# A change to a kernel

A Trainium2 kernel in raw Bass. Each change is traced through the code before it is run; then its result is given, and at the end why.

## The inputs

From the reference program:

~~~python
D_MODEL = 1024
BATCH = 1
SEQ = 256
DEPTH = 1
N_MEM = 256
HEAD_DIM = 64
FOX_HEADS = D_MODEL // HEAD_DIM
FOX_W = FOX_HEADS * HEAD_DIM
SB_HEADS = D_MODEL // HEAD_DIM
SB_W = SB_HEADS * HEAD_DIM
LRU_W = D_MODEL
LRU_BLOCKS = D_MODEL // HEAD_DIM
LRU_BW = LRU_W // LRU_BLOCKS
LRU_CONV = 4
LRU_C = 8.0
MEM_HEADS = 4
MEM_HD = D_MODEL // MEM_HEADS
MEM_W = MEM_HEADS * MEM_HD
N_BRANCH = 4
BRANCH_W = D_MODEL
D_FF = ((8 * D_MODEL // 3 + 255) // 256) * 256
FFN_CONV = 3
Q_BLOCK = 128
EPS = 1e-6
N_IN = 3 * FOX_W + FOX_HEADS + 2 * LRU_W + 3 * SB_W + MEM_W + N_BRANCH * D_MODEL
DEPTH_2 = 2
GRID_W = 64
CTX_LEN = 256
BRANCH_W_2 = 512
NA_HEADS = 8
NA_DH = BRANCH_W_2 // NA_HEADS
NA_WIN_R = 8
NA_WIN_C = 16
DA_HEADS = 4
DA_DH = 64
DA_VD = 2 * DA_DH
DA_QK = DA_HEADS * 2 * DA_DH
GM_GROUPS = 4
GM_CHUNK = 128
GM_GW = BRANCH_W_2 // GM_GROUPS
N_BRANCH_2 = 3
N_EXPERTS = 16
EC_CAPACITY = 2
EXPERT_FF = 1024
ROPE_THETA = 10000.0
ROPE_AXIS = DA_DH // 2
N_MOD = 6
def setup_inputs(seed=0):
    out = dict(first_inputs(seed))
    for name, value in second_inputs(seed + 1).items():
        if name != "x":
            out[name + "_2"] = value
    return out
def setup_inputs(seed=0):
    import zlib
    import numpy as np
    out = dict(_drawn_inputs(seed))
    spreads = {}
    factors = {'attn_norm_g': 5.416,
     'mem_norm_g': 8.0,
     'fox_q_norm_g': 8.0,
     'fox_k_norm_g': 8.0,
     'lru_conv_b': 4.619,
     'lru_b_a': 21.411,
     'lru_b_x': 8.0,
     'mem_q_norm_g': 8.0,
     'mem_k_norm_g': 8.0,
     'b_gate': 8.0,
     'ffn_norm_g': 4.198,
     'ffn_conv_b': 8.0,
     'g_norm1_2': 3.32,
     'g_norm2_2': 4.277,
     'na_rpb_2': 25.742,
     'da_lam_q1_2': 7.172,
     'da_lam_k1_2': 8.0,
     'da_lam_q2_2': 5.335,
     'da_lam_k2_2': 43.196,
     'da_subln_g_2': 25.078,
     'gm_ln_g_2': 5.86,
     'gm_ln_b_2': 8.0,
     'gm_b_s_2': 3.535}
    for name, (base, spread) in spreads.items():
        noise = np.random.default_rng([zlib.crc32(name.encode()), seed]).standard_normal(out[name].shape)
        drawn = base * np.exp(spread * noise) if base else spread * noise
        out[name] = jnp.asarray(drawn.astype(out[name].dtype))
    for name, factor in factors.items():
        out[name] = (out[name] * factor).astype(out[name].dtype)
    return out
~~~

## The kernel

This version passes the check below. Parts that the changes do not touch are left out, as marked.

~~~python
import math
from contextlib import ExitStack
import numpy as np
import concourse.bass as bass
from concourse import mybir
F32 = mybir.dt.float32
F32R = mybir.dt.float32r
ACT = mybir.ActivationFunctionType
ALU = mybir.AluOpType
AX = mybir.AxisListType
P = 128
D = 1024
DC = D // P
T = 256
TT = T // P
HD = 64
HEADS = D // HD
FF = 2816
FC = FF // P
LAYERS = 2
BW = 512
BC = BW // P
NA_HEADS = BW // HD
EXPERTS = 16
CAP = 2 * T // EXPERTS
# ... lines 26 to 30 left out
R = 6
LOAD_TURN = R * 2 // math.gcd(R, 2)
PIECE = 1024
WORDS = 2 * PIECE
AHEAD = 3
NB = 8
CREDIT = 4
WK_WORDS = 20736
TRI = 3 * P
# ... lines 40 to 48 stand in the diff
PAR1 = {}
_at = 0
for _name, _n in (("attn_g", DC), ("mem_g", DC), ("ffn_g", DC), ("fox_q_g", 1), ("fox_k_g", 1),
                  ("mem_q_g", 2), ("mem_k_g", 2), ("conv_w", 4 * DC), ("conv_b", DC), ("b_a", DC),
                  ("b_x", DC), ("lam", DC), ("b_gate", 4 * DC), ("ffn_w", 3 * FC), ("ffn_b", FC),
                  ("b_forget", 1), ("w_forget", DC * 16)):
    PAR1[_name] = (_at, _at + _n)
    _at += _n
# ... lines 57 to 59 left out
for _name, _n in (("g1", DC), ("g2", DC), ("subln", 1), ("b_s", 4), ("lam_q", 2),
                  ("lam_k", 2), ("w_router", DC * 32), ("g_final", DC)):
    PAR2[_name] = (_at, _at + _n)
    _at += _n
N_PAR2 = _at
N_PAR = max(N_PAR1, N_PAR2)
TILE = DC * 512
STREAM_WORDS = (6 + 4 + 6 + 6 + 16 + 2 + FC // 2) * TILE + FC * D \
    + LAYERS * ((12 + 8) * TILE + 3 * 2 * (TILE + BC * 512) + 2 * TILE)
# ... lines 69 to 72 left out
BLOCK = 4 * PIECE
EXPERT_BLOCKS = EXPERT_PIECES // 4
BLOCKS = EXPERTS * EXPERT_BLOCKS
EXPERTS_AT = []
# ... lines 77 to 82 left out
RAW = np.zeros(PIECES + 64, int)
# ... lines 84 to 87 left out
def _mark():
    at = 22 * 4
    def steps(part, slots, split):
        nonlocal at
        for slot in slots:
# ... lines 93 to 100 left out
    for layer in range(LAYERS):
# ... lines 102 to 107 left out
        EXPERTS_AT.append(at)
    assert at == PIECES
_mark()
def _block_places(layer):
# ... lines 112 to 123 stand in the diff
    name = BLOCK_AT[layer][b]
    return sum((l, i) < (layer, b) and BLOCK_AT[l][i] == name for l in range(layer + 1) for i in range(BLOCKS))
def halved_ahead_of(layer, b):
    return sum((l, i) < (layer, b) and halved(l, i) for l in range(layer + 1) for i in range(BLOCKS))
def held_by(layer, b):
    return max((i for i in range(b) if BLOCK_AT[layer][i] == BLOCK_AT[layer][b]), default=None)
SPLIT_AT = [p for p in range(PIECES) if RAW[p] == SPLIT]
SPLIT_NO = np.concatenate([[0], np.cumsum(RAW == SPLIT)])
GPS_LOW = np.zeros(PIECES + 64, bool)
def _mark_low():
# ... lines 134 to 136 left out
    for lo, hi in ((24, 40), (88, 152), *((block + l * layer + 12, block + l * layer + 32) for l in range(LAYERS)),
                   (block + 32, block + 35)):
        GPS_LOW[split[lo:hi]] = True
_mark_low()
class Cursor:
    def __init__(self, who):
# ... lines 143 to 148 left out
        self.turn = 0
# ... lines 150 to 165 left out
    def place(self, g):
        while len(self.places) <= g:
            b = self.ring[self.turn % len(self.ring)]
            self.places.append((b, self.uses[b]))
            self.uses[b] += 1
            self.turn += 1
        return self.places[g]
    def set_ring(self, banks):
# ... lines 174 to 176 left out
        self.ring, self.turn = list(banks), 0
    def next_bank(self):
        if self.g < len(self.places):
            return self.places[self.g]
        b = self.ring[self.turn % len(self.ring)]
# ... lines 182 to 194 left out
def span(i, n):
    return slice(i * n, i * n + n) if isinstance(i, int) else bass.ds(i * n, n)
def build(nc, a, out):
    ctx = ExitStack()
# ... lines 199 to 204 stand in the diff
            hi_place = place.enter_context(nc.sbuf_tensor("hi_place", [P, 2, WORDS], F32))
            A_place = place.enter_context(nc.sbuf_tensor("A_place", [P, 2, DC, 2 * T], F32))
            const = place.enter_context(nc.sbuf_tensor("const", [P, N_CONST], F32))
        ring_lo = ctx.enter_context(nc.sbuf_tensor("ring_lo", [P, R, WORDS], F32R))
        WKR = ctx.enter_context(nc.sbuf_tensor("WKR", [P, WK_WORDS], F32R))
        piece_hi = ctx.enter_context(nc.sbuf_tensor("piece_hi", [P, 4, PIECE], F32R))
        A = ctx.enter_context(nc.sbuf_tensor("A", [P, 2, DC, 2 * T], F32R))
        const_r = ctx.enter_context(nc.sbuf_tensor("const_r", [P, N_CONST], F32R))
        AH, AL = A[:, 0], A[:, 1]
        XT = sb("XT", [P, DC, 2 * T])
        par = sb("par", [P, N_PAR])
        MOD = sb("MOD", [P, LAYERS * MODC, 2])
        ada_par = sb("ada_par", [P, LAYERS * MODC + 2 * DC])
        CS = sb("CS", [P, DC, 32])
        gmod = sb("gmod", [P, DC, 2])
        small = sb("small", [P, 64])
        nvar = sb("nvar", [P, 4])
        idle = sb("idle", [P, 2])
        hvar = sb("hvar", [P, 4, 16])
        ps = ctx.enter_context(nc.psum_tensor("ps", [P, 8, 512], F32))
        def cst(name):
            lo, hi = CONSTS[name]
            return const[:, lo:hi]
        def p1(name, c=0, n=1):
            lo = PAR1[name][0] + c
            return par[:, lo:lo + n]
        def p2(name, c=0, n=1):
            lo = PAR2[name][0] + c
            return par[:, lo:lo + n]
        ident = cst("ident")
        ones = cst("ones")
        sb_eye = const_r[:, CONSTS["causal"][0]:CONSTS["causal"][0] + P]
        sb_mask = const_r[:, CONSTS["sb_mask"][0]:CONSTS["sb_mask"][1]]
        ROWS = const[:, CONSTS["causal"][0]:CONSTS["causal"][0] + 512]
# ... lines 239 to 248 left out
        landed = [sem(f"landed{s}") for s in range(R)]
# ... lines 250 to 254 left out
        block_landed = {name: sem(f"block_landed_{name}") for name in BLOCK_NAMES}
        second_half_landed = sem("second_half_landed")
        block_used = sem("block_used")
        stage_done = sem("stage_done")
        loads = sem("loads")
# ... lines 260 to 365 left out
        def split_hi(act, cur):
            no, slot, at = int(SPLIT_NO[cur.s]), cur.s // 2 % R, cur.s % 2 * PIECE
            act.wait_ge(landed[slot], cur.piece_use(cur.s, 1, 16, 2 * R))
# ... lines 369 to 374 left out
        def split_lo(eng, cur):
            no, slot, at = int(SPLIT_NO[cur.s]), cur.s // 2 % R, cur.s % 2 * PIECE
            eng.wait_ge(hi_done[no % 4], cur.split_use(cur.s, 1))
            to, of, hi = ring_lo[:, slot, at:at + PIECE], ring[:, slot, at:at + PIECE], f32(piece_hi[:, no % 4, :])
            if cur.who == "dve":
                nc.vector.tensor_tensor(to, of, hi, ALU.subtract).then_inc(lo_done[no % 4], 1)
            else:
                nc.gpsimd.tensor_tensor(to, of, hi, ALU.subtract).then_inc(lo_done[no % 4], 1)
# ... lines 383 to 389 left out
        def split_ahead(eng, cur):
            while True:
                while RAW[cur.s] and cur.s < PIECES:
                    cur.s += 1
                if cur.s >= [*EXPERTS_AT, PIECES][cur.base("moe") // EXPERTS] or SPLIT_NO[cur.s] >= SPLIT_NO[cur.p] + AHEAD or cur.s > cur.p + 2 * R - 2:
# ... lines 395 to 404 left out
        def next_piece(eng, cur, n=1):
# ... lines 406 to 413 left out
        def raw_piece(pe, cur):
            slot, at = cur.p // 2 % R, cur.p % 2 * PIECE
            assert RAW[cur.p]
            pe.wait_ge(landed[slot], 16 * (cur.p // (2 * R) + 1))
# ... lines 418 to 423 stand in the diff
                return A_place[:, 1].rearrange("p k t -> p (k t)")
            if name in ("near", "far"):
                return wk({"near": 8192, "far": 12288}[name], BLOCK)
            slot = 2 * int(name[4])
            return ring[:, slot:slot + 2, :].rearrange("p a w -> p (a w)")
        spare_const = const[:, CONSTS["swap"][0]:CONSTS["swap"][0] + WORDS]
        spare_context = XT[:, :, T:2 * T]
        def block_half(pe, layer, b, q, n):
            name = BLOCK_AT[layer][b]
# ... lines 433 to 436 left out
            if name == "spare" and q < 2:
                at = 2 * (2 * q + n)
                return spare_context[:, at:at + 2, :]
            place = spare_const if name == "spare" else block_place(name)
            at = (q - 2 if name == "spare" else q) * PIECE + n * 512
# ... lines 442 to 444 left out
        def piece_of(pe, cur):
            assert RAW[cur.p] == SPLIT
            j, slot, at = int(SPLIT_NO[cur.p]) % 4, cur.p // 2 % R, cur.p % 2 * PIECE
            pe.wait_ge(lo_done[j], cur.split_use(cur.p, 1))
            cur.p += 1
            return piece_hi[:, j, :], ring_lo[:, slot, at:at + PIECE]
        def three(out_, l, r, first, last):
            nc.tensor.matmul(out_, l[0], r[0], start=first, stop=False)
            nc.tensor.matmul(out_, l[0], r[1], start=False, stop=False)
            return nc.tensor.matmul(out_, l[1], r[0], start=False, stop=last)
        def idle_products(pe, n, out_):
            for _ in range(n):
                nc.tensor.matmul(out_, ident, const[:, 0:2 * P], start=True, stop=True)
        def idle_bank(pe, cur, n):
            b, used = cur.next_bank()
            if used:
                pe.wait_ge(bank_free[b], used)
            idle_products(pe, n, ps[:, b, 0:2 * P])
        def bank_parts(pe, cur, parts, turn=False):
            b = cur.bank()
            if cur.taken_before():
                pe.wait_ge(bank_free[b], cur.bank_use())
            for rows, at, n, pairs in parts:
                for k, (l, r) in enumerate(pairs):
                    if turn:
                        last = nc.tensor.transpose(ps[0:rows, b, at:at + n], l, r)
                    else:
                        last = nc.tensor.matmul(ps[0:rows, b, at:at + n], l, r,
                                                start=(k == 0), stop=(k == len(pairs) - 1))
            last.then_inc(bank_full[b], 1)
            cur.g += 1
        def read_bank(eng, cur, mine, op, piece=False):
# ... lines 477 to 485 left out
        def skip_fm(eng, cur, banks, kc=DC):
            for j in range(banks):
                read_bank(eng, cur, False, None, piece=(kc == DC or j % 2 == 1))
        def fm_banks(pe, cur, moving, n, banks, kc=DC, ready=None):
            for c in range(banks):
# ... lines 491 to 493 left out
                for k in range(kc):
                    block = c * kc + k
                    if block % 8 == 0:
                        hi, lo = piece_of(pe, cur)
# ... lines 498 to 500 left out
                    last = three(ps[:, b, 0:n], (hi[:, at], lo[:, at]), moving(k), k == 0, k == kc - 1)
# ... lines 502 to 507 left out
        def tm_piece(pe, cur, t0, tt, j):
            banks = [cur.bank(cur.g + m) for m in range(tt)]
            hi, lo = piece_of(pe, cur)
# ... lines 511 to 527 left out
        def copies(eng, who, cur, dst, banks, n, scale=1.0, func=None, tm=False, first=0, passed=0):
            if tm:
                next_piece(eng, cur, 3 - passed)
            for j in range(first, first + banks):
                def op(bank, j=j):
                    to, src = dst(j), bank[:, 0:n]
                    if len(to.shape) == 3:
                        src = src.rearrange("p (a t) -> p a t", a=to.shape[1])
# ... lines 536 to 540 left out
        def split_x_act(act, cur, groups):
            for src_, hi in groups:
                nc.scalar.activation(hi, src_, ACT.Copy).then_inc(x_hi, 1)
            cur.add("x", len(groups))
        def split_x_dve(dve, cur, groups):
            for n, (src_, hi, lo) in enumerate(groups):
                dve.wait_ge(x_hi, cur.base("x") + n + 1)
                nc.vector.tensor_tensor(lo, src_, f32(hi), ALU.subtract).then_inc(x_lo, 1)
# ... lines 549 to 576 left out
        def att_pe(pe, cur, at, also=lambda slot: None, idle_n=(0, 0)):
# ... lines 578 to 581 left out
            def scores(r):
# ... lines 583 to 587 left out
                for qt in range(2):
                    for a in range(2):
                        pairs = at["qk"](r, a, qt)
# ... lines 591 to 594 left out
            def turn(r, j):
# ... lines 596 to 646 left out
        def att_act(act, cur, steps, at, also=lambda slot: None):
# ... lines 648 to 651 left out
            def exps(r):
# ... lines 653 to 656 left out
                for a in range(2):
                    for qt in range(2):
                        src = t[:, a, qt, :] if at["bias"] else scores_of(r, nk)[:, a, qt, :]
# ... lines 660 to 663 left out
            def copy(r, j):
                act.wait_ge(att_turned, CREDIT + cbase + r * len(chunks) + j + 1)
                act.wait_ge(att_y, CREDIT + base + r)
                if nk > T:
                    dst, src = pt_all[:, chunks[j][0], :, :], ps[:, 4:6, :]
                    dst = dst.rearrange("p (b k) q -> p b (k q)", b=2)
                elif len(chunks[j]) == 2:
                    dst, src = pt_all[:, 0:2, 0:2, :].rearrange("p a k q -> p a (k q)"), ps[:, 4:6, :]
                else:
                    dst, src = pt_all[:, 0, 0:2, :].rearrange("p k q -> p (k q)"), ps[:, 4, :]
                nc.scalar.activation(dst, src, ACT.Copy).then_inc(att_copied, 1)
            def save(r):
                act.wait_ge(att_y, CREDIT + base + r + 1)
                dst, src = at["save"](r)
                nc.scalar.activation(dst, src, ACT.Copy).then_inc(att_saved, 1)
# ... lines 679 to 698 left out
        def att_dve(dve, cur, steps, at, also=lambda slot: None):
# ... lines 700 to 702 left out
            def maxima(r):
# ... lines 704 to 708 left out
                src = scores_of(r, nk)
                if at["bias"]:
                    dve.wait_ge(att_turned, CREDIT + cbase + (r + 1 - t_places(nk)) * nch)
                    at["bias"](r, src, steps, t_of(r, nk), read)
                    src = t_of(r, nk)
                nc.vector.tensor_reduce(nmax[r % 2], src, AX.X, ALU.max, negate=True).then_inc(att_nmax, 1)
# ... lines 715 to 765 left out
        CUM = wk(6400 + 6144 + 2048, 16, TRI)
# ... lines 767 to 778 left out
        def turn_in_read(eng, who, cur, tiles, col0, behind=None):
# ... lines 780 to 846 left out
        def main_norm_act(act, cur, steps, n, shift=None, split=True, streams=None):
# ... lines 848 to 863 left out
        def norm_low_dve(dve, cur, c, st, shift):
            tok = slice(st * T, (st + 1) * T)
            dve.wait_ge(x_hi, cur.base("x") + 1)
            if shift:
                nc.vector.scalar_tensor_tensor(AL[:, c, tok], HF[:, c, tok], shift(c, st), f32(AH[:, c, tok]),
                                               ALU.add, ALU.subtract).then_inc(x_lo, 1)
            else:
                nc.vector.tensor_tensor(AL[:, c, tok], HF[:, c, tok], f32(AH[:, c, tok]), ALU.subtract).then_inc(x_lo, 1)
            cur.add("x", 1)
        def main_norm_dve(dve, cur, steps, n, gain, shift=None, split=True, streams=None, between=lambda: None):
# ... lines 874 to 905 left out
        def norm_ready(pe, cur, n, streams=None):
# ... lines 907 to 911 left out
        def first_banks(pe, cur, moving, n, ready):
# ... lines 913 to 918 left out
            for k in range(DC):
                ready(k)
                at = slice(k * P, (k + 1) * P)
                for g, (hi, lo) in zip(gs, pieces):
                    last = three(ps[:, cur.bank(g), 0:n], (hi[:, at], lo[:, at]), moving(k), k == 0, k == DC - 1)
# ... lines 924 to 927 left out
        def head_norm(parts, chunks, width):
            at, placed = 0, []
            for j, (x, n, gain, post) in enumerate(parts):
                placed.append((x[:, :, 0:n], wk(2048 * j, chunks, n), slice(at, at + n // P), gain, post))
                at += n // P
# ... lines 933 to 939 stand in the diff
        def late_banks(cur, g, late):
            end = cur.g
            cur.g = g
            late()
            assert cur.g == g + TT
            return end
        def head_norm_pe(pe, cur, h, pieces=0, piece=lambda j: None, between=lambda: None, late=None):
# ... lines 947 to 965 left out
            for c in range(h["chunks"]):
# ... lines 967 to 970 left out
                else:
                    rows = lambda m: hvar[:, m, c * P // h["width"] * 2:c * P // h["width"] * 2 + 1].to_broadcast([P, P])
                bank_parts(pe, cur, [(P, m * P, P, [(rows(m), ident)]) for m in range(h["tiles"])], turn=True)
            cur.add("sq", len(h["parts"]))
            cur.add("r", 1)
        def head_norm_act(act, cur, steps, h, after_squares=lambda: None, ahead=lambda: None, between=lambda: None, late=None):
# ... lines 977 to 989 left out
        def qk_written(eng, cur, behind=0):
            for g in (cur.g - behind - 2, cur.g - behind - 1):
                eng.wait_ge(bank_free[cur.bank(g)], cur.bank_use(1, g))
        def head_norm_dve(dve, cur, steps, h, ahead=lambda: None, between=lambda: None, late=None):
# ... lines 994 to 1003 left out
            if h["width"] < P:
                steps(nc.vector.reciprocal(r, r))
                out = HEADS_OUT.rearrange("p m (e d) -> p (m e) d", e=HEADS)
                nc.vector.tensor_copy(out, hvar.rearrange("p m e -> p (m e)").unsqueeze(2).to_broadcast([P, 4 * HEADS, HD])).then_inc(norm_r, 1)
# ... lines 1008 to 1022 left out
        fox_norm = head_norm([(QT, T, lambda c: p1("fox_q_g"), HD ** -0.5), (KT, T, lambda c: p1("fox_k_g"), 1.0)],
                             DC, HD)
# ... lines 1025 to 1033 left out
        def v_pe(pe, cur, kv=0):
# ... lines 1035 to 1047 left out
        def v_read(eng, who, cur, h, passed=0):
            copies(eng, who, cur, lambda j: VT[:, j, h * 512:(h + 1) * 512], TT, 512, tm=True, passed=passed)
        def forget_pe(pe, cur):
            wf = p1("w_forget", 0, DC * 16).rearrange("p (k h) -> p k h", k=DC)
            bank_parts(pe, cur, [(16, 0, T, [(wf[:, k, :], HF[:, k, 0:T]) for k in range(DC)])])
# ... lines 1053 to 1063 left out
        def gates_dve(dve, steps):
            dve.wait_ge(fox_e, 1)
            steps(nc.vector.scalar_tensor_tensor(FG[0:16, 2, :], FG[0:16, 0, :], 0.0, FG[0:16, 1, :],
                                                 ALU.min, ALU.subtract))
            nc.vector.tensor_tensor_scan(FG[0:16, 0, :], FG[0:16, 3, :], FG[0:16, 2, :], 0.0, ALU.mult, ALU.add)\
                .then_inc(fox_cum, 1)
        def forget_pool(pool, cur):
            pool.wait_ge(fox_cum, 1)
# ... lines 1072 to 1084 stand in the diff
            return ps[:, 2 * (r % 2):2 * (r % 2) + 2, 0:TRI]
        fox_pt = wk(ATT_PT, 2, 512)[:, :, 0:TRI]
        later, earlier = slice(0, T), slice(T, TRI)
        def fox_pe(pe, cur, also):
# ... lines 1089 to 1097 left out
            def turn(r):
# ... lines 1099 to 1102 left out
                for a in range(2):
                    for at, block in ((0, 2), (1, 0), (2, 1)):
                        last = nc.tensor.transpose(ps[:, 4 + a, at * P:(at + 1) * P], t[:, a, block * P:(block + 1) * P], ident)
                last.then_inc(att_turned, 1)
            def product(r):
                pe.wait_ge(att_copied, CREDIT + r + 1)
                for k, rows, cols in ((0, slice(0, T), slice(0, T)), (1, slice(P, T), slice(T, TRI))):
# ... lines 1110 to 1117 left out
            for r in range(HEADS // 2):
                turn(r)
                also(2 * r + 1)
                product(r)
                if r + 1 < HEADS // 2:
                    also(2 * r + 2)
                if r + 2 < HEADS // 2:
                    scores(r + 2)
            fox_counts(cur)
        def fox_counts(cur):
            for kind in ("att", "att_c", "att_b"):
                cur.add(kind, HEADS // 2)
        def fox_act(act, cur, also):
# ... lines 1131 to 1140 left out
            for r in range(HEADS // 2):
                act.wait_ge(att_turned, CREDIT + r + 1)
                act.wait_ge(att_y, CREDIT + r)
                nc.scalar.activation(fox_pt, ps[:, 4:6, 0:TRI], ACT.Copy).then_inc(att_copied, 1)
# ... lines 1145 to 1152 left out
        def fox_dve(dve, cur, steps, also):
            def maxima(r):
# ... lines 1155 to 1158 left out
                nc.vector.tensor_tensor(t, fox_ps(r), CUM[:, 2 * r:2 * r + 2, :], ALU.subtract).then_inc(att_read, 1)
# ... lines 1160 to 1209 left out
        def sb_pe(pe, cur):
# ... lines 1211 to 1220 left out
            def turn(r):
# ... lines 1222 to 1249 left out
        def sb_act(act, cur, steps):
# ... lines 1251 to 1262 left out
            for r in range(SB_ROUNDS):
                act.wait_ge(sb_turned, CREDIT + r + 1)
                act.wait_ge(sb_y, CREDIT + r)
                nc.scalar.activation(SB_PT, ps[:, 4:6, 0:TRI], ACT.Copy).then_inc(sb_copied, 1)
# ... lines 1267 to 1272 left out
        def sb_dve(dve, cur, steps):
            flat = lambda x: x.rearrange("p a k -> p (a k)")
            nc.vector.tensor_copy(sb_eye, ident)
            nc.vector.tensor_copy(sb_mask, cst("sb_mask")).then_inc(sb_ready, 1)
# ... lines 1277 to 1325 left out
        def lru_pe(pe, cur):
            for i in range(24):
                sb_piece_pe(pe, cur, i)
                if i < DC:
                    if i == 0:
                        pe.wait_ge(loads, 16 * LOADS["lru_w"])
# ... lines 1332 to 1406 left out
        def merge_pe(pe, cur, branches, kc, n, ada=None):
# ... lines 1408 to 1428 left out
        def mix_lo_pool(pool, cur, n, chunks):
            for c in chunks:
                pool.wait_ge(mix_hi, cur.base("mix") + c + 1)
                nc.gpsimd.tensor_tensor(AL[:, c, 0:n], MIXT[:, c, 0:n], f32(AH[:, c, 0:n]), ALU.subtract).then_inc(mix_lo, 1)
# ... lines 1433 to 1456 left out
        def merge_dve(dve, cur, steps, branches, kc, n, y, ada=None):
# ... lines 1458 to 1467 left out
            for i in range(branches):
                dve.wait_ge(y_hi, cur.base("y") + 1 + i)
                nc.vector.tensor_tensor(yl, y[:, i, :, 0:n], f32(yh), ALU.subtract).then_inc(y_lo, 1)
# ... lines 1471 to 1500 left out
        def out_dve(dve, cur, n, gain=None):
# ... lines 1502 to 1520 left out
        def up_loop(eng, cur, tile_, steps=None, per=0):
# ... lines 1522 to 1573 left out
        def down_read(eng, cur, read, behind=None):
# ... lines 1575 to 1658 left out
        def wide_piece_pe(pe, cur, tt, part):
            hi, lo = piece_of(pe, cur)
# ... lines 1661 to 1675 left out
        def wide_piece_read(eng, who, cur, tt, i, dst):
# ... lines 1677 to 1680 left out
            for j in range(tt // 2):
                def op(bank, j=j):
                    to, src = dst[:, 2 * j:2 * j + 2, cols], bank.rearrange("p (m c) -> p m c", m=2)
# ... lines 1684 to 1693 left out
        def rope_dve(dve, cur, steps, i):
            x = qk3(i, T)[0][:, i % BC, 0:T]
            b, use = cur.bank(), cur.bank_use(1)
            read_bank(dve, cur, True, lambda bank: nc.vector.tensor_tensor(ROT, bank[:, 0:T], cst("sin"), ALU.mult))
            steps(nc.vector.tensor_tensor(x, x, cst("cos"), ALU.mult))
# ... lines 1699 to 1737 left out
                wide_piece_pe(pe, cur, tt, i % 2)
        def gated_read(eng, who, cur, i, tt):
            if i < 8:
                wide_piece_read(eng, who, cur, tt, i % 4, GV if i < 4 else GU)
# ... lines 1742 to 1748 stand in the diff
        def lam_start_dve(dve):
            nc.vector.tensor_tensor(lamp, p2("lam_q", 0, 2), p2("lam_k", 0, 2), ALU.mult).then_inc(lam_prod, 1)
        def lam_dve(dve, cur, steps, lam_init, g):
            dve.wait_ge(bank_free[cur.bank(g)], cur.bank_use(1, g))
            steps(nc.vector.tensor_tensor(nlam, small[:, 59:60], small[:, 58:59], ALU.subtract))
# ... lines 1754 to 1761 left out
        def gmlp_pe(pe, cur, tt, layer, lam_init):
# ... lines 1763 to 1770 left out
            pe.wait_ge(loads, 16 * LOADS["ln"][layer])
            for m in range(tt):
                pe.wait_ge(ln_done, cur.base("ln") + m + 1)
                bank_parts(pe, cur, [(P, g * P, P, [(GWS[:, g, :], GV[:, m, g * P:(g + 1) * P])]) for g in range(4)])
            for m in range(tt):
                g = cur.g - tt
                pe.wait_ge(bank_free[cur.bank(g)], cur.bank_use(1, g))
                bank_parts(pe, cur, [(P, c * P, P, [(GU[:, m, c * P:(c + 1) * P], ident)]) for c in range(BC)], turn=True)
# ... lines 1779 to 1790 left out
        def gmlp_dve(dve, cur, steps, tt, layer, lam_init):
# ... lines 1792 to 1797 left out
            def layer_norm():
                dve.wait_ge(ln_sd, layer + 1)
                steps(nc.vector.reciprocal(var, var))
                dve.wait_ge(loads, 16 * LOADS["ln"][layer])
# ... lines 1802 to 1930 left out
        def route_pool(pool, cur, st):
            for m in range(2 * st):
# ... lines 1933 to 1935 left out
                nc.gpsimd.tensor_tensor(h2_low(st)[:, m, :], H2[m], f32(H2_HI[:, m, :]), ALU.subtract).then_inc(h2_lo, 1)
# ... lines 1937 to 1941 left out
        def route_dve(dve, cur, steps, st, ada):
# ... lines 1943 to 1988 left out
            slots = cst("slots").unsqueeze(1).to_broadcast([P, EXPERTS, CAP])
# ... lines 1990 to 2160 left out
        def scatter_dve(dve, cur, st, layer, behind=lambda c: None):
# ... lines 2162 to 2174 left out
        NORMS = 3 + 2 * LAYERS
        def turn_out_pe(pe, cur, h):
            pe.wait_ge(gained, 4 * (h + 1))
            for m in range(TT):
                bank_parts(pe, cur, [(P, c * P, P, [(GAINED[:, 4 * h + c, m * P:(m + 1) * P], ident)])
                                     for c in range(4)], turn=True)
# ... lines 2181 to 2183 left out
        def final_dve(dve, cur):
# ... lines 2185 to 2188 left out
            scatter_dve(dve, cur, 1, LAYERS - 1, behind)
# ... lines 2190 to 2203 left out
        def final_act(act, cur, steps):
# ... lines 2205 to 2210 left out
            act.wait_ge(bank_free[cur.bank(g + 2)], cur.bank_use(1, g + 2))
            nc.scalar.activation(nvar[:, 0:TT], nvar[:, 0:TT], ACT.Sqrt).then_inc(norm_sd, 1)
            act.wait_ge(rstd_ready, NORMS)
            for h, at in enumerate((g, g + 3)):
# ... lines 2215 to 2222 stand in the diff
        ended = []
        OUT_DONE = [17, 24]
        @block.sync
        def _(sp):
            def load(t, j):
                sp.dma_start(ring[:, j, :], a["stream"][one(t)].rearrange("a p w -> (a p) w")).then_inc(landed[j], 16)
            sp.dma_start(const[:, 0:P], a["const"][:, 0:P]).then_inc(first_loads, 16)
            sp.dma_start(XIN_TM[:, 0:2, :], a["x"].rearrange("a (m p) d -> p (a m) d", p=P)).then_inc(first_loads, 16)
            sp.dma_start(XIN_TM[:, 2:4, :], a["mem"].rearrange("a (m p) d -> p (a m) d", p=P)).then_inc(first_loads, 16)
            sp.dma_start(const[:, P:], a["const"][:, P:]).then_inc(const_load, 16)
            for j in range(R):
                load(j, j)
            def one_load(t):
                q = 2 * (t - R) + 1
                sp.wait_ge(piece_used[q % 4], q // 4 + 1)
                load(t, t % R)
            def run(t, end):
                turns = (end - t) // LOAD_TURN
                with sp.Fori(0, turns) as i:
                    for j in range(LOAD_TURN):
                        q = 2 * (t + j - R) + 1
                        sp.wait_ge(piece_used[q % 4], i * (LOAD_TURN // 2) + (q // 4 + 1))
                        load(i * LOAD_TURN + (t + j), (t + j) % R)
                for u in range(t + turns * LOAD_TURN, end):
                    one_load(u)
            def wait_block_used(layer, b):
                done = EXPERTS * layer + b // EXPERT_BLOCKS
                part = b % EXPERT_BLOCKS // 2
                if b % 2 == 0:
                    sp.wait_ge(block_used, 3 * done + part + 1)
                else:
                    sp.wait_ge((moe_h, moe_g, moe_y)[part], done + 1)
            def wait_ring_used(layer, name):
                for slot in (2 * int(name[4]), 2 * int(name[4]) + 1):
                    held = EXPERTS_AT[layer] // 2 - 1
                    held -= (held - slot) % R
                    q = 2 * held + 1
                    sp.wait_ge(piece_used[q % 4], q // 4 + 1)
            def load_block(layer, b):
                name = BLOCK_AT[layer][b]
                words = a["blocks"][layer, b]
                if name == "spare":
                    sp.dma_start(spare_context, words[:, 0:WORDS].rearrange("p (k t) -> p k t", k=DC)).then_inc(block_landed[name], 16)
                    sp.dma_start(spare_const, words[:, WORDS:BLOCK]).then_inc(second_half_landed, 16)
                elif halved(layer, b):
                    sp.dma_start(block_place(name)[:, 0:WORDS], words[:, 0:WORDS]).then_inc(block_landed[name], 16)
                    sp.dma_start(block_place(name)[:, WORDS:BLOCK], words[:, WORDS:BLOCK]).then_inc(second_half_landed, 16)
                else:
                    sp.dma_start(block_place(name), words).then_inc(block_landed[name], 16)
            def first_blocks(layer, order):
                for b in order:
                    name = BLOCK_AT[layer][b]
                    if name == "hi":
                        sp.wait_ge(stage_done, 4 * OUT_DONE[layer])
                    if name == "near":
                        sp.wait_ge(h2_lo, (4, 6)[layer])
                    if name[:4] == "ring":
                        wait_ring_used(layer, name)
                    load_block(layer, b)
            def blocks(layer, at):
# ... lines 2283 to 2300 stand in the diff
            sp.wait_ge(rows_dve, 2)
            sp.dma_start(rows[:, 1, :], OUT[:, 1, :]).then_inc(stored, 16)
            sp.wait_ge(stored, 32)
        @block.tensor
        def _(pe):
# ... lines 2306 to 2346 left out
            pe.wait_ge(loads, 16 * LOADS["ctx"])
# ... lines 2348 to 2497 left out
        def _(dve):
# ... lines 2499 to 2539 left out
            dve.wait_ge(loads, 16 * LOADS["par"][0])
            gmod_dve(dve, steps, "g1", 1)
            barrier(dve, cur)
            for layer in range(LAYERS):
# ... lines 2544 to 2549 left out
                dve.wait_ge(loads, 16 * LOADS["nab"][layer])
# ... lines 2551 to 2580 left out
                if layer == LAYERS - 1:
                    final_dve(dve, cur)
                else:
                    scatter_dve(dve, cur, n // T, layer)
                    split_ahead(dve, cur)
                    dve.wait_ge(loads, 16 * LOADS["par"][layer + 1])
# ... lines 2587 to 2591 left out
        def _(pool):
# ... lines 2593 to 2598 left out
            pool.dma_start(par[:, 0:N_PAR1], a["par1"]).then_inc(loads, 16)
            pool.wait_ge(loads, 16 * LOADS["start"])
# ... lines 2601 to 2607 left out
            pool.dma_start(LW, a["lru_w"]).then_inc(loads, 16)
            pool.wait_ge(loads, 16 * LOADS["lru_w"])
# ... lines 2610 to 2613 left out
            lows(pool, cur)
            mix_lo_pool(pool, cur, T, range(DC))
            pool.dma_start(CTX_TM, a["ctx"].rearrange("a (m p) d -> p (a m) d", p=P)).then_inc(loads, 16)
            squares_pool(pool, cur, steps, SQ_OUT, T)
# ... lines 2618 to 2627 stand in the diff
                pool.dma_start(NAB.rearrange("p a b c t -> p (a b c t)"), a["na_bias"][layer]).then_inc(loads, 16)
                barrier(pool, cur)
                lows(pool, cur)
                pool.wait_ge(loads, 16 * (n_loads + 1))
                barrier(pool, cur)
                pool.dma_start(GWS, a["w_s"][layer]).then_inc(loads, 16)
                pool.dma_start(GLN[:, 0, :], a["ln_g"][layer].partition_broadcast(P)).then_inc(loads, 16)
                pool.dma_start(GLN[:, 1, :], a["ln_b"][layer].partition_broadcast(P)).then_inc(loads, 16)
                lows(pool, cur)
                pool.wait_ge(loads, 16 * (n_loads + 4))
# ... lines 2638 to 2650 left out
                n_loads += 4
                if layer < LAYERS - 1:
                    pool.dma_start(par[:, 0:N_PAR2], a["par2"][layer + 1]).then_inc(loads, 16)
                    n_loads += 1
                    pool.wait_ge(loads, 16 * n_loads)
                squares_pool(pool, cur, steps, SQ_BACK, n)
                if layer < LAYERS - 1:
# ... lines 2658 to 2663 left out
def _stream(x):
    parts = []
    blocks = np.zeros((LAYERS, BLOCKS, P, BLOCK), np.float32)
    def put(w):
        parts.append(w.reshape(P, -1))
    def tm(w, lo, hi):
        w = _rows(w)
        for c in range(lo, hi, 512):
            put(w[:, :, c:c + 512])
    def fm(w, lo, hi):
        w = _rows(w)[:, :, lo:hi]
# ... lines 2675 to 2707 left out
    for l in range(LAYERS):
# ... lines 2709 to 2724 left out
        for e in range(EXPERTS):
            for i, name in enumerate(("w_e1_2", "w_e3_2", "w_e2_2")):
                w = _rows(x[name][l, e]).reshape(P, 2, BLOCK)
                for h in range(2):
                    blocks[l, EXPERT_BLOCKS * e + 2 * i + h] = w[:, h]
    assert sum(w.shape[1] for w in parts) == STREAM_WORDS, (sum(w.shape[1] for w in parts), STREAM_WORDS)
    stream = np.zeros((N_SLOTS, P, WORDS), np.float32)
# ... lines 2732 to 2736 left out
            at, w = at + n, w[:, n:]
    return stream, blocks
def _constants():
    i = np.arange(P)
# ... lines 2741 to 2748 stand in the diff
    c["sb_mask"] = np.concatenate([np.zeros((P, P)), strict, np.full((P, 1), -NEG), strict, np.zeros((P, 1))], axis=1)
    start = np.zeros((P, 2, SB))
    start[:, :, [T - 1, TRI]] = 1.0
    c["sb_start"] = start
    f = i % 64
    inv = (np.float32(10000.0) ** (-np.arange(0, 32, 2, dtype=np.float32) / np.float32(32))).astype(np.float32)
    place = np.where((f < 32)[:, None], (t // GRID)[None, :], (t % GRID)[None, :]).astype(np.float32)
    ang = place * inv[f % 16][:, None]
    c["cos"], c["sin"] = np.cos(ang), np.sin(ang)
    swap = np.zeros((P, P))
    for p in range(P):
        first = p % 32 < 16
# ... lines 2761 to 2770 stand in the diff
    return const
def _params(table, values, n):
    par = np.zeros((P, n), np.float32)
    for name, (lo, hi) in table.items():
        v = values[name]
        par[:v.shape[0], lo:hi] = v.reshape(v.shape[0], -1)
    return par
def _layout(x):
    const = _constants()
# ... lines 2780 to 2782 left out
    par1 = dict(attn_g=_chunks(x["attn_norm_g"][0]), mem_g=_chunks(x["mem_norm_g"][0]),
# ... lines 2784 to 2789 left out
                b_forget=x["b_forget"][0].reshape(16, 1), w_forget=_rows(w_in[:, 3 * D:3 * D + HEADS]))
    lru_w = np.zeros((P, 2, DC, P), np.float32)
    for g, name in enumerate(("lru_w_a", "lru_w_x")):
        for b in range(16):
            o = 64 * (b % 2)
            lru_w[o:o + 64, g, b // 2, o:o + 64] = x[name][0, b]
    both = np.stack([_chunks(x["c_2"][0]), _chunks(x["c_ctx_2"])], axis=2)
    par2 = []
    q = np.arange(T)
# ... lines 2799 to 2802 left out
    na = np.full((LAYERS, P, 8, 2, T), NEG, np.float32)
    for l in range(LAYERS):
# ... lines 2805 to 2812 left out
    stream, blocks = _stream(x)
    return {
        "stream": stream, "blocks": blocks, "x": x["x"], "mem": x["mem"], "ctx": x["ctx_2"], "const": const,
        "ada_par": np.concatenate([_chunks(b) for b in x["b_ada_2"]] + [both.reshape(P, 2 * DC)], axis=1),
        "par1": _params(PAR1, par1, N_PAR1), "par2": np.stack(par2), "lru_w": lru_w,
        "na_bias": na.reshape(LAYERS, P, -1), "w_s": np.ascontiguousarray(x["gm_w_s_2"].transpose(0, 3, 1, 2)),
        "ln_g": x["gm_ln_g_2"], "ln_b": x["gm_ln_b_2"],
    }
# ... lines 2821 to 2827 stand in the diff
        arrays[f"in_{name}"] = v
        aps[name] = nc.dram_tensor(f"in_{name}", v.shape, mybir.dt.from_np(v.dtype), kind="ExternalInput").ap()
    aps["cum_scratch"] = nc.dram_tensor("cum_scratch", (HEADS, T), F32).ap()
    out = nc.dram_tensor("out_0", (1, T, D), F32, kind="ExternalOutput").ap()
# ... lines 2832 to 2834 left out
~~~

## The check

Each version is built for the chip and then run in the instruction-level simulator with its race detector on. The run must end, and the outputs must be finite and agree with the reference within bounds. A version can fail by a data race, a semaphore race, a deadlock, NaN or inf, wrong values, a read of memory that it has not written, or a refusal by the build. The simulator fills memory that was never written with NaN and refuses most reads of bytes that still belong to an earlier tile.

## Change 1, to the kernel above

~~~diff
--- before.py
+++ after.py
@@ -40,9 +40,9 @@
 SB = TRI + 2
 CONSTS = {}
 _at = 0
-for _name, _n in (("ident", P), ("tri", P), ("ones", P), ("swap", P), ("causal", 2 * P),
+for _name, _n in (("ident", P), ("ones", 2), ("swap", P), ("causal", 2 * P),
                   ("sb_mask", SB), ("sb_start", 2 * SB), ("cos", T), ("sin", T),
-                  ("slots", CAP), ("head_sum", DC * 16)):
+                  ("slots", CAP), ("head_sum", 2)):
     CONSTS[_name] = (_at, _at + _n)
     _at += _n
 N_CONST = _at
@@ -112,12 +112,12 @@
     oldest = EXPERTS_AT[layer] // 2 % R
     pairs = [f"ring{((oldest + 1) // 2 + j) % 3}" for j in range(3)]
     if layer == 0:
-        once, turn = ["hi", "far", *pairs, "near"], ["hi", "far", *pairs]
+        once, turn = ["extra", "hi", "far", "near", *pairs], ["extra", "hi", "far", *pairs]
     else:
-        once, turn = [*pairs, "hi", "far", "near", "a1", "spare"], [*pairs, "hi", "far", "a1"]
+        once, turn = ["extra", *pairs, "hi", "near", "far", "a1", "spare"], ["extra", *pairs, "hi", "far", "a1"]
     return once + [turn[i % len(turn)] for i in range(BLOCKS - len(once))]
 BLOCK_AT = [_block_places(layer) for layer in range(LAYERS)]
-BLOCK_NAMES = ("hi", "far", "near", "a1", "spare", "ring0", "ring1", "ring2")
+BLOCK_NAMES = ("extra", "hi", "far", "near", "a1", "spare", "ring0", "ring1", "ring2")
 def halved(layer, b):
     return b == BLOCKS - 1 or BLOCK_AT[layer][b] == "spare"
 def transfers_into(layer, b):
@@ -199,6 +199,7 @@
     with ctx:
         sb = lambda name, shape: ctx.enter_context(nc.sbuf_tensor(name, shape, F32))
         sem = lambda name: ctx.enter_context(nc.semaphore(name))
+        extra = sb("extra", [P, BLOCK])
         with ExitStack() as place:
             ring = place.enter_context(nc.sbuf_tensor("ring", [P, R, WORDS], F32))
             WK = place.enter_context(nc.sbuf_tensor("WK", [P, WK_WORDS], F32))
@@ -418,6 +419,8 @@
             cur.p += 1
             return ring[:, slot, at:at + PIECE]
         def block_place(name):
+            if name == "extra":
+                return extra[:, :]
             if name == "hi":
                 return hi_place[:, :, :].rearrange("p a w -> p (a w)")
             if name == "a1":
@@ -933,7 +936,7 @@
             return dict(parts=placed, tiles=at, chunks=chunks, width=width, cols=2 * max(chunks * P // width, 1) if width >= P else HEADS)
         def head_sums(h, c):
             if h["width"] < P:
-                return cst("head_sum")[:, 18 * c:18 * c + 2], 2 * c, True, True
+                return cst("head_sum"), 2 * c, True, True
             head = c * P // h["width"]
             return ones[:, 0:2], 2 * head, c * P % h["width"] == 0, (c + 1) * P % h["width"] == 0
         ROWS_AHEAD = NB - TT
@@ -1072,13 +1075,14 @@
             pool.dma_start(a["cum_scratch"], FG[0:16, 0, :]).then_inc(loads, 16)
             pool.wait_ge(loads, 16 * LOADS["cum_out"])
             src = a["cum_scratch"].rearrange("h t -> (h t)").partition_broadcast(P).rearrange("p (h t) -> p h t", h=HEADS)
-            pool.dma_start(CUM[:, :, 0:T], src).then_inc(loads, 16)
-            pool.dma_start(CUM[:, :, T:TRI], src[:, :, 0:P]).then_inc(loads, 16)
+            for h in range(0, HEADS, 4):
+                pool.dma_start(CUM[:, h:h + 4, 0:T], src[:, h:h + 4, :]).then_inc(loads, 16)
             pool.wait_ge(loads, 16 * LOADS["cum_in"])
-            mask = cst("causal").unsqueeze(1).to_broadcast([P, 4, 2 * P])
+            mask = cst("causal")[:, 0:P].unsqueeze(1).to_broadcast([P, 4, P])
             for h in range(0, HEADS, 4):
-                c = CUM[:, h:h + 4, P:TRI]
-                nc.gpsimd.tensor_tensor(c, c, mask, ALU.subtract)
+                c = CUM[:, h:h + 4, :]
+                nc.gpsimd.tensor_tensor(c[:, :, T:TRI], c[:, :, 0:P], mask, ALU.subtract)
+                nc.gpsimd.tensor_tensor(c[:, :, P:T], c[:, :, P:T], mask, ALU.subtract)
         def fox_t(r):
             return wk((0, 1024, 4096, 5120)[r % 4], 2, TRI)
         def fox_ps(r):
@@ -1742,7 +1746,7 @@
         lamp = small[:, 56:58]
         def lam_pe(pe, cur):
             pe.wait_ge(lam_prod, cur.base("lam") * 2 + 1)
-            bank_parts(pe, cur, [(P, 0, 2, [(ones, lamp)])])
+            bank_parts(pe, cur, [(P, 0, 2, [(ones[:, 0:1].to_broadcast([P, P]), lamp)])])
             cur.add("lam", 1)
         def lam_act(act, cur):
             read_bank(act, cur, True, lambda bank: nc.scalar.activation(small[:, 58:60], bank[:, 0:2], ACT.Exp))
@@ -2215,8 +2219,8 @@
                 act.wait_ge(bank_full[cur.bank(at)], cur.bank_use(1, at))
                 nc.scalar.activation(OUT[:, 0, h * 512:(h + 1) * 512], ps[:, cur.bank(at), :], ACT.Copy,
                                      scale=nvar[:, 0:1]).then_inc(rows_act, 1)
-        LOADS = {"start": 1, "cum_out": 2, "cum_in": 4, "lru_w": 5, "ctx": 6}
-        LOADS["par"] = [7 + 5 * l for l in range(LAYERS)]
+        LOADS = {"start": 1, "cum_out": 2, "cum_in": 6, "lru_w": 7, "ctx": 8}
+        LOADS["par"] = [9 + 5 * l for l in range(LAYERS)]
         LOADS["nab"] = [LOADS["par"][l] + 1 for l in range(LAYERS)]
         LOADS["ln"] = [LOADS["par"][l] + 4 for l in range(LAYERS)]
         block = ctx.enter_context(nc.Block())
@@ -2283,18 +2287,23 @@
                 for b in range(at, BLOCKS):
                     wait_block_used(layer, held_by(layer, b))
                     load_block(layer, b)
-            run(R, EXPERTS_AT[0] // 2 - 10)
-            first_blocks(0, [0, 1])
+            run(R, EXPERTS_AT[0] // 2 - 20)
+            load_block(0, 0)
+            run(EXPERTS_AT[0] // 2 - 20, EXPERTS_AT[0] // 2 - 10)
+            first_blocks(0, [1, 2])
             run(EXPERTS_AT[0] // 2 - 10, EXPERTS_AT[0] // 2)
-            first_blocks(0, [5, 2, 3, 4])
-            blocks(0, 6)
+            first_blocks(0, [3, 4, 5, 6])
+            blocks(0, 7)
             for t in range(EXPERTS_AT[0] // 2, EXPERTS_AT[0] // 2 + R):
                 name = f"ring{t % R // 2}"
                 wait_block_used(0, max(b for b in range(BLOCKS) if BLOCK_AT[0][b] == name))
                 one_load(t)
-            run(EXPERTS_AT[0] // 2 + R, EXPERTS_AT[1] // 2)
-            first_blocks(1, [0, 1, 2, 3, 4, 6, 7, 5])
-            blocks(1, 8)
+            run(EXPERTS_AT[0] // 2 + R, EXPERTS_AT[0] // 2 + 3 * R)
+            wait_block_used(0, max(b for b in range(BLOCKS) if BLOCK_AT[0][b] == "extra"))
+            load_block(1, 0)
+            run(EXPERTS_AT[0] // 2 + 3 * R, EXPERTS_AT[1] // 2)
+            first_blocks(1, [1, 2, 3, 4, 6, 7, 8, 5])
+            blocks(1, 9)
             rows = out.rearrange("a (m p) d -> p (a m) d", p=P)
             sp.wait_ge(rows_act, 2)
             sp.dma_start(rows[:, 0, :], OUT[:, 0, :]).then_inc(stored, 16)
@@ -2618,10 +2627,10 @@
             barrier(pool, cur)
             barrier(pool, cur)
             pool.dma_start(par[:, 0:N_PAR2], a["par2"][0]).then_inc(loads, 16)
-            pool.wait_ge(loads, 16 * 7)
+            pool.wait_ge(loads, 16 * LOADS["par"][0])
             squares_pool(pool, cur, steps, SQ_DOWN, 2 * T)
             barrier(pool, cur)
-            n_loads = 7
+            n_loads = LOADS["par"][0]
             for layer in range(LAYERS):
                 n = T if layer == LAYERS - 1 else 2 * T
                 assert n_loads == LOADS["par"][layer], (n_loads, layer)
@@ -2741,8 +2750,7 @@
     t = np.arange(T)
     c = {}
     c["ident"] = np.eye(P)
-    c["tri"] = (i[:, None] >= i[None, :])
-    c["ones"] = np.ones((P, P))
+    c["ones"] = np.ones((P, 2))
     row = (i[:, None] + P * np.arange(2)[None, :])
     c["causal"] = np.tile(np.where(i[None, :] <= i[:, None], 0.0, NEG), (1, 2))
     strict = np.where(i[None, :] < i[:, None], 0.0, NEG)
@@ -2761,10 +2769,7 @@
         swap[p + 16 if first else p - 16, p] = -1.0 if first else 1.0
     c["swap"] = swap
     c["slots"] = np.broadcast_to(np.arange(CAP), (P, CAP))
-    hs = np.zeros((P, DC, 16))
-    for k in range(DC):
-        hs[i, k, 2 * k + i // HD] = 1.0
-    c["head_sum"] = hs
+    c["head_sum"] = i[:, None] // HD == np.arange(2)[None, :]
     const = np.zeros((P, N_CONST), np.float32)
     for name, (lo, hi) in CONSTS.items():
         const[:, lo:hi] = np.asarray(c[name], np.float32).reshape(P, -1)
@@ -2821,7 +2826,7 @@
 def kernel(**inputs):
     import concourse.bacc as _bacc
     from concourse.bass_utils import run_bass_kernel_spmd as _run
-    nc = _bacc.Bacc("TRN2", target_bir_lowering=False, num_devices=1)
+    nc = _bacc.Bacc("TRN2", target_bir_lowering=False, num_devices=1, dynamic_dma_scratch_size=2048)
     arrays, aps = {}, {}
     for name, v in _layout({k: np.asarray(v) for k, v in inputs.items()}).items():
         v = np.ascontiguousarray(v)
~~~

### Trace

1. The diff, in order.
- CONSTS: `tri` is removed, `ones` goes from 128 columns to 2, `head_sum` from 128 to 2, so every later constant moves.
- Block places: a name `extra` joins both layers, `near` changes rank, and `BLOCK_NAMES` gains a semaphore.
- SBUF: `extra` [P, 4096] F32 is added; `block_place` returns it.
- `head_sums` returns the two-column constant.
- `forget_pool`: four CUM loads in place of two, and eight mask operations in place of four.
- `lam_pe`: a broadcast column of `ones` becomes the stationary operand.
- LOADS is renumbered, with matching Pool counts.
- Sync queue: `extra` is loaded early in each layer, and block indices shift.
- Host constants change, and `dynamic_dma_scratch_size=2048` is added.

2. Constant offsets. SB = 386. Before: ident 0, tri 128, ones 256, swap 384, causal 512, sb_mask 768, sb_start 1154, cos 1926, sin 2182, slots 2438, head_sum 2470, end 2598. After: ident 0, ones 128, swap 130, causal 258, sb_mask 514, sb_start 900, cos 1672, sin 1928, slots 2184, head_sum 2216, end 2218. `spare_const` is swap plus 2048 words: 384..2432 before, 130..2178 after. Does it reach `slots` or `ones`? It ends 6 words short of slots and starts where ones ends, so neither is overwritten.

3. Does anything use absolute columns of `const`? `idle_products` does: `nc.tensor.matmul(out_, ident, const[:, 0:2 * P], start=True, stop=True)`. Columns 0..256 were ident and tri, which the spare load never touched. They now hold ident, ones and the first 126 columns of swap. The layer 1 transfer `sp.dma_start(spare_const, words[:, WORDS:BLOCK])` therefore writes 130..256, inside that read. The transfer follows `sp.wait_ge(stage_done, 4 * OUT_DONE[layer])` through the earlier `hi` entry, so idle products before that stage end are ordered. Ones between stage 24 and the PE's wait for the spare block would not be. The only printed caller of `idle_products` is `idle_bank`; the callers of `idle_bank` are left out, and `att_pe` has `idle_n=(0, 0)`. Attention precedes the stage. No printed call falls in the window, so this remains a real exposure without a demonstrated access.

4. Small constants. The old slice for chunk c started at 18c: row c of a [8, 16] table, columns 2c and 2c+1, holding 1 where `i // HD` is 0 or 1. The new `i[:, None] // HD == np.arange(2)[None, :]` is that [128, 2] table for every c. `head_sums` otherwise reads only `ones[:, 0:2]`. Apart from `lam_pe` (step 5) and `idle_products` (step 3), any other reads of `ones` or `tri` are in omitted lines.

5. `lam_pe`: lhsT is [128, 128] with a zero free step, rhs [128, 2], output 128 partitions by 2. Each product is still the column sum of `lamp` in every row. Dim 0 still steps one row, and `head_norm_pe` already uses a broadcast stationary operand through `to_broadcast([P, P])`. The values are unchanged.

6. Space, in bytes per partition. ring 49152, WK 82944, hi 16384, A 32768, const 8872, XT 16384 make 206504. par is max(343, 289) words, 1372, giving 207876. With MODC = 48 (6 modulations of 8 chunks; its line is left out), MOD 768 and ada_par 448 give 209092. CS 1024, gmod 64, small 256, nvar 16, idle 8 and hvar 256 give 210716. `extra` adds 16384: 227100. The Trainium skill's SBUF page gives 224 KiB, 229376, less the descriptor scratch. If 2048 replaces the 16 KiB carveout, about 227,200 remain: under 100 spare. Rounding const, par, nvar and idle to 32 bytes costs 24 + 4 + 16 + 24 = 68, which likely still fits. `extra` is allocated before the inner `ExitStack`, so the F32 and F32R aliases still start together.

7. Does the smaller scratch hold the Pool descriptors? The old CUM load had 16 runs for each of 128 partitions: 128 data descriptors per engine at 8 partitions each. One new load has 4 runs, 32 data descriptors plus completion. At 16 bytes each, 2048 bytes hold 128, so one new load fits. The other printed Pool loads are mostly one or a few runs per partition: ctx has 2, 16 per engine. The Trainium skill warns of a hang on overflow but does not say how queued loads reclaim ring space. Four CUM loads together come to 132, slightly above 128; whether the ring waits is not decided by printed lines.

8. CUM contents. Loads for h = 0, 4, 8, 12 fill `CUM[:, h:h + 4, 0:T]`. Then cols 256..384 become cols 0..128 minus the causal mask, and cols 128..256 are reduced in place. Before, cols 256..384 were a second copy of cols 0..128, and the tiled mask went over 128..384. The results are identical. The first operation reads 0..128 and writes 256..384; the second touches only 128..256, so order between them does not matter. Every Q7 core stays on its own partitions.

9. LOADS. par1 is 1, cum out 2, four loads make 6, lru_w 7, ctx 8, par2 9. `pool.wait_ge(loads, 16 * LOADS["cum_in"])` asks 96, reachable only when all four have landed, so mixed completions cannot satisfy it early. lru_w is issued after that and waited at 112; ctx follows at 128, then par at 144. Layer 0 takes nab to 10 and three loads to 13, which equals `ln` = 9 + 4; `n_loads += 4` agrees. par[1] is 14 = 9 + 5. The counts close.

10. Layer 0 blocks. Six blocks per expert give 96. Stream words give 226 pieces plus 124 per layer, 474 in all; as `_mark` places them, EXPERTS_AT is 398 and 474, in slots 199 and 237. Sync runs 6..179, loads `extra`, runs 179..189, loads hi and far, runs 189..199, then near and rings ring1, ring2, ring0. `extra` needs no wait for its first write: no other tensor has those bytes. Reloads: b = 7 waits for block 0 with `block_used` ≥ 1; b = 13 waits for block 7 with `moe_h` ≥ 2; b = 91 waits for block 85 with `moe_h` ≥ 15. Block 95 is ring2, halved. `transfers_into` counts by name, so landing values follow.

11. Crossing into layer 1. Slots 199..204 wait for the last ring blocks (90, 94, 95). After slot 216, Sync waits for the last `extra` block, 91: expert 15, second half of w_e1, `moe_h` ≥ 16. That is its reader's signal, so the overwrite is ordered. A cycle is not visible: slots 205..216 need layer 1 pieces only, and no layer 1 stream piece needs `extra`.

12. Layer 1 order is ring2, ring0, ring1, hi, far, a1, spare, near: indices 1, 2, 3, 4, 6, 7, 8, 5, matching `once`. `blocks(1, 9)` starts with extra held by 0, then rings held by 1, 2, 3, hi by 4, far by 6, a1 by 7. Spare moves from block 7 to 8, the first half of w_e3; `halved` follows the name. The last block becomes ring0 instead of hi, and `halved` covers b = 95 by index. Closed.

13. Ranking. Loads, values, block recycling and space close on the printed lines. The riskiest new access is the spare transfer into const 130..256 beneath `idle_products`; the stage wait covers calls before it, and nothing printed shows a later call in the window. Descriptor room is the second doubt. Passing is modestly favoured, with a data race the leading alternative.

Verdict before the run: it passes the check (chance of passing: 57 in 100).

### Result

The version failed with a data race.

~~~text
RaceCondition: Single-core race (core 0)
WRITE(const) without proper synchronization with prior op READ(const) which is PE instruction #11652, but this WRITE is only synchronized with PE instructions through #11649. The current op is SDMA packets on HWDGE queue of SP (qSPDynamicHW) engines 0,1,2,3,4,5,6,7,8,9,10,11,12,13,14,15 (#346 on engine 0).
Prior Instruction I-14190 :  PE Matmult out=[dt.float32@ps_set+512:[[4096, 128], [1, 256]]] in=[dt.float32@const_set:[[2218, 128], [1, 256]], dt.float32@const_set:[[2218, 128], [1, 128]]] start_tensor_calc=True stop_tensor_calc=True tile_size=(128, 128) tile_position=(0, 0) 
Current Instruction I-557 :  SP DMACopy out=[dt.float32@const_set+130:[[2218, 128], [1, 2048]]] in=[dt.float32@in_blocks_set+54528000:[[4096, 128], [1, 2048]]] queue=qSPDynamicHW mode=Copy oob_is_err=True cce_op=AluOpType.bypass single_packet=False ant_dge_precooked=True  update:S[second_half_landed]+=16
~~~

## Trying a fix

Step 3 found it: the idle matmul reading const 0..256 (PE #11652) is the prior READ, and the const+130 transfer of 2048 words (I-557) is the spare load. Synchronization reaches only #11649. The overlap is 130..256, so the idle read must stay below 130.

~~~diff
--- before.py
+++ after.py
@@ -457,6 +457,6 @@
             return nc.tensor.matmul(out_, l[1], r[0], start=False, stop=last)
         def idle_products(pe, n, out_):
-            for _ in range(n):
-                nc.tensor.matmul(out_, ident, const[:, 0:2 * P], start=True, stop=True)
+            for _ in range(2 * n):
+                nc.tensor.matmul(out_[:, 0:P], ident, ident, start=True, stop=True)
         def idle_bank(pe, cur, n):
             b, used = cur.next_bank()
~~~

Both operands are now `ident`, columns 0..128, below the transfer's 130..2178. Doubling the loop keeps the number of streamed columns. Semaphore counts and space do not change. Slicing assumes each `out_` is two-dimensional, and no reader may depend on its second half, which rests on left-out callers. The larger risk is a later layer 1 fault in block recycling that this race hid; the constants under the spare keep their order, so passing is favoured. Chance of passing: 77 in 100.

The patched version passed the check.

The run confirms that the shortened read was enough, in the simulator and not on a chip. The patch cures the fault: no operand of the idle products now lies in the overwritten columns, and no wait was added. The forecast's "must stay below 130" is too strict: ordering the load behind the idle read would also have removed the race. It gives up the single 256-column instruction for two of 128, and the second half of `out_` is no longer written. That this half is unused rests on left-out callers, as the forecast says. No other printed read needs the same mending.

## Why change 1 failed

A load may overwrite bytes only after every earlier read of them is ordered before it. `idle_products` carries no increment of its own, so only a later PE increment could cover it. Before the change `spare_const` began at column 384, outside the read.

On a chip the idle sum appears to be unused: `idle_products` signals nothing, and no printed line reads its sum. The torn read would then only feed a discarded result.

The trace in hindsight. Step 3 had the overlap, the transfer and the unordered window after stage 24, then discounted them: "No printed call falls in the window". It leaned on "Attention precedes the stage", as if every idle product came before the stage end, although it had noted that the callers of `idle_bank` are left out. No printed line establishes that order, and the message shows it false of this read, which lies past the last synchronized PE instruction. What the printed code does show is that in layer 1's `first_blocks` SP has no wait before the spare load beyond the `stage_done` reached through hi and the waits for the ring slots. There `h2_lo` is waited on only at near, after spare.

Step 13 rests its verdict on the same gap: "the stage wait covers calls before it" is true but says nothing of calls after it. The offsets of step 2 and the sum of step 6 recount correctly, and the message's row length confirms N_CONST. The descriptor arrangement doubted in step 7 is unchanged in the patched version, which passed.

To carry over. When constants are repacked and part of the table is later overwritten as load space, recheck every read, by name or by absolute column, against the new overwritten range. Include filler matmuls whose results are unused: the race detector counts their reads, and where such a read overlaps the range and has no increment of its own, it needs a later one to order it before the load.
